# A change to a kernel

A Trainium2 kernel in Tile. Each change is traced through the code before it is run; then its result is given, and at the end why.

## The inputs

From the reference program:

~~~python
D_MODEL = 1024
BATCH = 1
SEQ = 256
DEPTH = 2
HEAD_DIM = 64
A_HEADS = 8
B_HEADS = 4
C_HEADS = 4
A_WIDTH = A_HEADS * HEAD_DIM
B_WIDTH = B_HEADS * HEAD_DIM
C_WIDTH = C_HEADS * HEAD_DIM
MIX_WIDTH = A_WIDTH + B_WIDTH + C_WIDTH
MOBA_BLOCK = 256
MOBA_TOPK = 3
MOBA_QCHUNK = 128
RET_CHUNK = 256
MLSTM_CHUNK = 128
PAD_MULT = 256
CONV_K = 4
RMS_EPS = 1e-6
HEAD_NORM_EPS = 1e-5
ROPE_BASE = 10000.0
SPLIT_SIZES = [A_WIDTH] * 4 + [B_WIDTH] * 4 + [C_WIDTH] * 5 + [C_HEADS, C_HEADS]
N_IN = sum(SPLIT_SIZES)
DEPTH_2 = 1
GRID_W = 64
D_MIX = D_MODEL
N_Q_HEADS = 8
N_KV_HEADS = 2
GQA_GROUP = N_Q_HEADS // N_KV_HEADS
ATTN_W = N_Q_HEADS * HEAD_DIM
KV_W = N_KV_HEADS * HEAD_DIM
LRU_W = D_MIX - ATTN_W
LRU_BLOCKS = 8
LRU_BW = LRU_W // LRU_BLOCKS
LRU_C = 8.0
CONV_W = 4
CONV_PAD_L = 2
ROPE_THETA = 10000.0
ROPE_HALF = HEAD_DIM // 2
Q_BLOCK = 128
N_EXPERTS = 32
TOP_K = 4
D_FF = D_MODEL
SWIGLU_ALPHA = 1.702
SWIGLU_LIMIT = 7.0
MOE_BLOCK = 256
NORM_EPS = 1e-5
def setup_inputs(seed=0):
    out = dict(first_inputs(seed))
    for name, value in second_inputs(seed + 1).items():
        if name != "x":
            out[name + "_2"] = value
    return out
def setup_inputs(seed=0):
    import zlib
    import numpy as np
    out = dict(_drawn_inputs(seed))
    spreads = {}
    factors = {'b_gate_2': 8.0, 'b_up_2': 24.172, 'b_down_2': 8.0}
    for name, (base, spread) in spreads.items():
        noise = np.random.default_rng([zlib.crc32(name.encode()), seed]).standard_normal(out[name].shape)
        drawn = base * np.exp(spread * noise) if base else spread * noise
        out[name] = __import__('jax').numpy.asarray(drawn.astype(out[name].dtype))
    for name, factor in factors.items():
        out[name] = (out[name] * factor).astype(out[name].dtype)
    return out
~~~

## The kernel

This version passes the check below. Parts that the changes do not touch are left out, as marked.

~~~python
from collections import deque
from contextlib import ExitStack
import numpy as np
import concourse.bass as bass
import concourse.tile as tile
from concourse import mybir
F32 = mybir.dt.float32
F32R = mybir.dt.float32r
I32 = mybir.dt.int32
AF = mybir.ActivationFunctionType
OP = mybir.AluOpType
AX = mybir.AxisListType
NEG = -1e30
CAP = 64
LOOK = 3
def _cols(v):
    return np.asarray(v).reshape(-1, 128).T
def _col_layout():
# ... lines 19 to 25 stand in the diff
    return at, off
COLS, NCOLS = _col_layout()
ROWS = {"final": (0, 1024), "final2": (1024, 1024), "gb0": (2048, 8), "gb1": (2056, 8), "qg": (2064, 64),
        "kg": (2128, 64), "br": (2192, 32)}
NROWS = 2224
CST = {}
def _constants():
    f = np.float32
    p = np.arange(128)
    parts = []
    def add(name, a):
        a = np.asarray(a, f).reshape(128, -1)
        CST[name] = (sum(b.shape[1] for b in parts), a.shape[1])
        parts.append(a)
    add("ident", np.eye(128))
    slopes = np.exp2(f(-8.0) * np.arange(1, 9, dtype=f) / f(8)).astype(f)
    def bias(q, k):
        d = q[:, None] - k[None, :]
        b = -(slopes[None, :, None] * d[:, None, :].astype(f))
        return np.where(d[:, None, :] >= 0, b, f(NEG))
    add("abias", np.concatenate([bias(p, p), bias(p + 128, np.arange(256))], axis=2))
    lg = np.log(f(1) - np.exp2(f(-5) - np.arange(4, dtype=f))).astype(f)
    def decay(k, q):
        d = q[None, :] - k[:, None]
        e = np.exp(lg[None, :, None] * np.maximum(d, 0)[:, None, :].astype(f)) * f(0.125)
        return np.where(d[:, None, :] >= 0, e, f(0))
    add("decay", np.concatenate([decay(p, np.arange(256)), decay(p + 128, p + 128)], axis=2))
    add("mask", np.concatenate([np.where(p[:, None] > p[None, :], f(1e30), f(0)), np.zeros((128, 128), f)], axis=1))
    pos = (np.arange(2)[None, :] * 128 + p[:, None]).astype(f)
    th = (f(1) / (f(10000.0) ** np.linspace(0, 1, 32, dtype=f))).astype(f)
    ang = pos[:, :, None] * th
    add("rcos", np.concatenate([np.cos(ang), np.cos(ang)], axis=2))
    add("rsin", np.concatenate([-np.sin(ang), np.sin(ang)], axis=2))
    inv = (f(10000.0) ** (-np.arange(16, dtype=f) / f(16))).astype(f)
    rc = [np.floor(pos / 64)[:, :, None] * inv, (pos % 64)[:, :, None] * inv]
    add("ccos", np.concatenate([np.cos(a) for a in rc for _ in range(2)], axis=2))
    add("csin", np.concatenate([s * np.sin(a) for a in rc for s in (-1, 1)], axis=2))
    add("before", (p[:, None] < p[None, :]))
    add("slot", np.tile(np.arange(64), 2)[None, :] + np.zeros((128, 1)))
    add("owner", np.where(p[:, None] // 64 == p[None, :] // 64, p[:, None] % 32, -1))
    return np.ascontiguousarray(np.concatenate(parts, axis=1), dtype=f)
# ... lines 67 to 71 left out
def _prep(i):
    a = {k: np.asarray(v) for k, v in i.items()}
    z = {}
    def tiles(w, c, n):
        return np.ascontiguousarray(w[:, c:c + n].reshape(2, 4, 128, n).transpose(0, 2, 1, 3).reshape(2, 128, 4 * n))
    for l in range(2):
        for name, c, n in SEC1:
            z[f"w{l}_{name}"] = tiles(a["w_in"][l], c, n)
# ... lines 80 to 82 left out
    heads = np.concatenate([np.arange(64) + 64 * h for h in (0, 4, 1, 5, 2, 6, 3, 7)])
# ... lines 84 to 87 left out
    for name in ("w_gate_2", "w_up_2", "w_down_2"):
        w = a[name][0].reshape(32, 4, 2, 128, 1024).transpose(0, 1, 3, 2, 4)
        z[name] = np.ascontiguousarray(w).reshape(32, 4, 128, 2048)
    z["w_router"] = a["w_router_2"][0].reshape(8, 128, 32).transpose(1, 0, 2).reshape(128, 256)
    bd = np.zeros((128, 2, 2, 4, 128), np.float32)
# ... lines 93 to 97 left out
    b = np.stack([a["b_gate_2"][0], a["b_up_2"][0]], axis=1).reshape(32, 2, 2, 512).transpose(2, 0, 1, 3)
    z["bias"] = np.stack([b, b], axis=1).reshape(128, 1024)
    z["b_down"] = a["b_down_2"][0][:, :768].reshape(32, 3, 256).transpose(1, 0, 2).reshape(96, 256)
    z["b_down_end"] = a["b_down_2"][0][:, 768:].reshape(32, 2, 128).transpose(1, 0, 2).reshape(64, 128)
    c = np.zeros((128, NCOLS), np.float32)
    def put(name, v, off=0):
        v = _cols(v)
        c[:, COLS[name][0] + off:COLS[name][0] + off + v.shape[1]] = v
    for l in range(2):
        put(f"norm{l}", a["norm_w"][l])
        put(f"y{l}", a["ret_norm_w"][l])
        put(f"y{l}", a["mlstm_norm_w"][l], 2)
        put(f"cw{l}", a["conv_w"][l])
        put(f"cb{l}", a["conv_b"][l])
    put("n1g", a["norm1_g_2"][0])
    put("final", a["final_norm_w"])
    put("cw2", a["conv_w_2"][0])
    put("cb2", a["conv_b_2"][0])
    put("ba", a["lru_ba_2"][0])
    put("bi", a["lru_bi_2"][0])
    put("lam", a["lru_lam_2"][0])
# ... lines 119 to 124 stand in the diff
    z["x"] = np.ascontiguousarray(a["x"].reshape(2, 128, 1024).transpose(1, 0, 2))
    z["const"] = CONST
    return {k: np.ascontiguousarray(v) for k, v in z.items()}
class _Chains:
    def __init__(self):
        self.now, self.chains = 0, []
    def add(self, *steps, after=None):
        if after is not None and after in self.chains:
            after[0].extend(steps)
            return after
        self.chains.append([deque(steps), self.now + steps[0][0]])
        return self.chains[-1]
# ... lines 137 to 154 left out
def _build(tc, T, out):
    nc = tc.nc
    V, S, G, PE = nc.vector, nc.scalar, nc.gpsimd, nc.tensor
    ctx = ExitStack()
    keep = ctx.enter_context(tc.tile_pool(name="keep", bufs=1))
    small = ctx.enter_context(tc.tile_pool(name="small", bufs=2))
    big = ctx.enter_context(tc.tile_pool(name="big", bufs=1))
    def slot(i, dt=F32):
        return big.tile([128, 2048], dt, name=f"s{i}")
    order, seq = [], []
    def sections(prefix, secs, pairs):
        for n, _, c in secs:
            for h in range(2):
                seq.extend([(len(order), 0), (len(order), 1)])
                order.append((f"{prefix}_{n}", h, c))
        at = {}
        for p in pairs:
            h = p // 4
            for c in range(2):
                if (c, h) not in at:
                    at[c, h] = len(order)
                    order.append((f"{prefix}_o{c}", h, 512))
                seq.append((at[c, h], p % 4 // 2))
# ... lines 178 to 185 left out
    def give(*slots):
        free.extend(slots)
        while free and nxt[0] < len(order):
            name, ix, n = order[nxt[0]]
            i = free.popleft()
            t = slot(i)
            m = 2 if nxt[0] == 0 else 4
            for o in range(0, 4, m):
                nc.sync.dma_start(t[:, o * n:(o + m) * n], T[name][ix][:, o * n:(o + m) * n])
            loaded[nxt[0]] = (t, i)
            nxt[0] += 1
    def release(i):
        give(loaded.pop(i)[1])
    x = keep.tile([128, 2, 1024], F32, name="x")
    cst = keep.tile([128, 512], F32, name="cst")
    cols = keep.tile([128, NCOLS], F32, name="cols")
    nc.scalar.dma_start(cst[:, :128], T["const"][:, CST["ident"][0]:CST["ident"][0] + 128])
    for hf in range(2):
        nc.sync.dma_start(x[:, hf, :], T["x"][:, hf, :])
    nc.scalar.dma_start(cols, T["cols"])
    ident, before, slots, owner = (cst[:, o:o + 128] for o in range(0, 512, 128))
    give(0, 1, 2, 3)
# ... lines 208 to 210 left out
    def col(name, j, n=1):
        return cols[:, COLS[name][0] + j:COLS[name][0] + j + n]
    def load_const(d, name):
        o, n = CST[name]
        nc.sync.dma_start(d, T["const"][:, o:o + n])
    def load_row(d, name, q=None):
        o, n = ROWS[name]
        (q or nc.scalar).dma_start(d, T["rows"][0:1, o:o + n].to_broadcast([128, n]))
    def sm(name, *shape, dt=F32, bufs=None):
        return small.tile([128, *shape], dt, name=name, bufs=bufs or 2)
    def rsqrt(y, v, n, room=None):
        i, t = room or (sm("rs_i", 20, dt=I32)[:, :n], sm("rs_t", 20)[:, :n])
        V.tensor_scalar(i, v.bitcast(I32), 1, None, op0=OP.arith_shift_right)
        V.tensor_scalar(y.bitcast(I32), i, -1.0, float(0x5F3759DF), op0=OP.mult, op1=OP.add)
        for _ in range(3):
# ... lines 226 to 228 left out
    def rstd(y, ss, n, width, eps):
        v = sm("ms", 20)[:, :n]
        V.tensor_scalar(v, ss, 1.0 / width, eps, op0=OP.mult, op1=OP.add)
        rsqrt(y, v, n)
    def log1p(y, n):
        s, s2, p = (sm(f"l1_{k}", 8)[:, :n] for k in range(3))
        V.tensor_scalar(s, y, 2.0, None, op0=OP.add)
        V.reciprocal(s, s)
        V.tensor_tensor(s, s, y, op=OP.mult)
        V.tensor_tensor(s2, s, s, op=OP.mult)
# ... lines 239 to 241 left out
        V.scalar_tensor_tensor(p, p, 1.0, s, op0=OP.add, op1=OP.mult)
        V.tensor_scalar(p, p, 2.0, None, op0=OP.mult)
# ... lines 244 to 250 left out
    ps = p1.enter_context(tc.tile_pool(name="ps", bufs=1, space=bass.MemoryType.PSUM))
    mid = p1.enter_context(tc.tile_pool(name="mid", bufs=2))
    def bank(tag, bufs=1):
        return ps.tile([128, 512], F32, name=tag, bufs=bufs)
    npj = [0]
    def pj(s=None):
        npj[0] += 1
        return bank("pj" + (s or "ab"[(npj[0] - 1) // 2 % 2]), 2)
    def sc():
        return bank("sc", 2)
    def two(t):
        return t.rearrange("p (a b) -> p a b", a=2)
# ... lines 263 to 266 left out
    def split_chunk():
# ... lines 268 to 270 left out
        t = slot(4 + pos[0] % (LOOK + 1), F32R).rearrange("p (a k c) -> p a k c", a=2, k=2)
# ... lines 272 to 276 left out
        if eh == "A":
            S.activation(h, w, AF.Copy)
        else:
            V.tensor_copy(h, w)
        (V if el == "V" else G).tensor_tensor(lo, w, h.bitcast(F32), op=OP.subtract)
# ... lines 282 to 290 left out
    def mm3(d, ah, al, bh, bl, start, stop):
        PE.matmul(d, ah, bh, start=start, stop=False, skip_group_check=True)
        PE.matmul(d, ah, bl, start=False, stop=False, skip_group_check=True)
        PE.matmul(d, al, bh, start=False, stop=stop, skip_group_check=True)
    def sec_tok(a, n=512, s=None):
        t = [pj(s), pj(s)]
        for c in range(4):
            h, lo = next_chunk()
            for k in range(2):
                kt = 2 * c + k
                for hf in range(2):
                    q = slice(128 * hf, 128 * hf + 128)
                    mm3(t[hf][:, :n], a[0][:, kt, q], a[1][:, kt, q], h[:, k, :], lo[:, k, :], kt == 0, kt == 7)
                todo.turn()
        return t
    def sec_feat(a, s=None):
        t = [pj(s), pj(s)]
        for c in range(4):
            h, lo = next_chunk()
            for k in range(2):
                kt = 2 * c + k
                for fb in range(4):
                    f = slice(128 * fb, 128 * fb + 128)
                    d = t[fb // 2][:, 256 * (fb % 2):256 * (fb % 2) + 256]
                    mm3(d, h[:, k, f], lo[:, k, f], a[0][:, kt, :], a[1][:, kt, :], kt == 0 and fb % 2 == 0, kt == 7)
                todo.turn()
        return [two(v) for v in t]
    def split_T(t, dst, kt, g):
        S.activation(dst[0][:, kt, :], t, AF.Copy, scale=g)
        V.scalar_tensor_tensor(dst[1][:, kt, :], t, g, dst[0][:, kt, :].bitcast(F32), op0=OP.mult, op1=OP.subtract)
    def to_T(src, dst, kt, gain):
        t = two(bank("tr"))
        for i in range(2):
            for hf in range(2):
                PE.transpose(t[:, i, 128 * hf:128 * hf + 128], src(kt + i, hf), ident)
        for i in range(2):
            split_T(t[:, i, :], dst, kt + i, gain(kt + i) if gain else 1.0)
    def parts(i):
        return [slot(i + k, F32R).rearrange("p (k t) -> p k t", k=8) for k in range(2)]
    last = [None]
    def x_T(hf, t=None):
        if t is None:
            t = [two(bank("tr")), two(bank("pv")), two(sc()), two(sc())]
        for kt in range(8):
            last[0] = PE.transpose(t[kt // 2][:, kt % 2, 128 * hf:128 * hf + 128], x[:, hf, 128 * kt:128 * kt + 128], ident)
        return t
    def x_stats(eps, junk, bc=True, on_act=False):
        ss, r, rh = sm("ss", 2), sm("rr", 2), sm("rh", 2)
        for hf in range(2):
            sum_sq(ss[:, hf:hf + 1], x[:, hf, :], junk[:, hf, :], hf or on_act)
        rstd(r, ss, 2, 1024, eps)
        V.tensor_scalar(rh, r, 0.5, None, op0=OP.mult)
        if bc:
            spread(r)
        return r, rh
    def spread(r):
        def step():
            t = bank("tr")
            for hf in range(2):
                PE.matmul(t[:, 128 * hf:128 * hf + 128], r[:, hf:hf + 1].to_broadcast([128, 128]), ident, start=True, stop=True)
            S.activation(rbc, t[:, 0:256], AF.Copy)
        todo.add((3, step))
    def out_proj(yT, pairs):
        t = [[pj(), pj()] for _ in range(2)]
# ... lines 355 to 366 left out
        for hf in range(2):
# ... lines 368 to 372 left out
        for hf in range(2):
# ... lines 374 to 377 left out
        t = mid.tile([128, 512], F32, name="th")[:, :src.shape[-1]]
        S.activation(t, src, AF.Tanh, scale=0.5)
        V.scalar_tensor_tensor(dst, t, 1.0, src, op0=OP.add, op1=OP.mult)
    def gate2(dst, src, r):
        t = mid.tile([128, 512], F32, name="t2")[:, :src.shape[-1]]
        S.activation(t, src, AF.Copy, scale=r)
        silu2(dst, t)
    def head_norm(y, gate, dst):
        v, g = (u.rearrange("p a (h d) -> p (a h) d", d=64) for u in (y, gate))
        st = {}
        def centre():
# ... lines 389 to 392 left out
            st["sq"] = mid.tile([128, 512], F32, name="t2")
            S.activation(st["sq"], y.rearrange("p a b -> p (a b)"), AF.Square)
        def scale():
# ... lines 396 to 399 left out
        def gated():
            V.scalar_tensor_tensor(dst, y, 0.5, gate, op0=OP.mult, op1=OP.mult)
        return [(1, centre), (2, scale), (3, gated)]
    s21, s22, s23 = slot(21), slot(22), slot(23)
# ... lines 404 to 419 left out
    def hybrid(l, xt):
        hT, yT = parts(8), parts(10)
        for kt in range(8):
# ... lines 423 to 427 left out
        four = lambda v: v.rearrange("p (a b) -> p a b", a=4)
        t13, t14, t15, t16, t17, t18 = (slot(i) for i in range(13, 19))
# ... lines 430 to 441 left out
        st = {}
# ... lines 443 to 573 left out
        for hf in range(2):
# ... lines 575 to 586 left out
        for hf in range(2):
# ... lines 588 to 595 left out
        for hf in range(2):
# ... lines 597 to 608 left out
        todo.add((2, c_last), after=c_sc)
        st["b_T"] = todo.add((3, lambda: b_T(0)), (1, lambda: b_T(1)))
        t = sec_tok(hT)
        for hf in range(2):
# ... lines 613 to 628 left out
        t = sec_tok(hT)
        for hf in range(2):
            gate2(gA[:, hf, :], t[hf], r[:, hf:hf + 1])
        t = sec_tok(hT)
        todo.flush()
        for hf in range(2):
            S.activation(av[:, hf, :], t[hf], AF.Copy, scale=r[:, hf:hf + 1])
        todo.add((2, lambda: a_mix(0)), (1, lambda: a_mix(1)), (3, lambda: to_T(ysrc, yT, 0, None)), (1, lambda: to_T(ysrc, yT, 2, None)))
        out_proj(yT, PAIRS1)
    def mixer(xt):
        hT, yT = parts(8), parts(10)
        gain = sm("gain", 8, bufs=1)
        V.tensor_tensor(gain, col("n1g", 0, 8), col("final", 0, 8), op=OP.mult)
        for kt in range(8):
            split_T(xt[kt // 2][:, kt % 2, :], hT, kt, gain[:, kt:kt + 1])
        r = two_norms()
        y = two(slot(12))
        four = lambda v: v.rearrange("p (a b) -> p a b", a=4)
        flat = lambda v: v.rearrange("p a b -> p (a b)")
        t13, t14, t15, t16, t17, t18, t21, t22, t23 = (slot(i) for i in (13, 14, 15, 16, 17, 18, 21, 22, 23))
        cx, xc = four(t13[:, 0:1024]), four(t13[:, 1024:2048])
        pT = [t14[:, 1024 * k:1024 * k + 1024].rearrange("p (h q) -> p h q", h=8) for k in range(2)]
        aT, va = t15[:, 0:1280].rearrange("p (a b) -> p a b", a=5), two(t15[:, 1280:1536])
        ct, sn = (t15[:, o:o + 256].rearrange("p (j a d) -> p j a d", j=2, a=2) for o in (1536, 1792))
        gl = two(t16[:, 0:1024])
        hs = [four(t16[:, 1024:2048]), four(t18[:, 0:1024])]
        qk = two(t17[:, 0:1280])
        cc, cs = two(t17[:, 1280:1408]), two(t17[:, 1408:1536])
        la = [four(t18[:, 1024:2048]), four(t22[:, 1024:2048])]
        li = [four(t22[:, 0:1024]), four(t23[:, 0:1024])]
        lt = [four(t23[:, 1024:2048]), four(t17[:, 0:1024])]
        lw = t21.rearrange("p (d g b f) -> p d g b f", d=2, g=2, b=4)
        nc.scalar.dma_start(t21, T["lru_w"])
        load_const(flat(cc), "ccos")
        load_const(flat(cs), "csin")
        lam, hb = sm("lam", 3, 8, bufs=1), sm("hb", 2, 8, bufs=1)
        l, m4 = col("lam", 0, 8), lam[:, 1, :]
        V.scalar_tensor_tensor(lam[:, 0, :], l, -1.0, l, op0=OP.mult, op1=OP.max)
        S.activation(lam[:, 0, :], lam[:, 0, :], AF.Exp, scale=-1.0)
        p = log1p(lam[:, 0, :], 8)
        V.tensor_scalar(m4, l, -1.0, 0.0, op0=OP.mult, op1=OP.max)
        V.tensor_tensor(m4, m4, p, op=OP.add)
        V.tensor_scalar(m4, m4, 4.0, None, op0=OP.mult)
        V.tensor_scalar(lam[:, 2, :], m4, -1.0, None, op0=OP.mult)
        V.tensor_scalar(hb[:, 0, :], col("ba", 0, 8), 0.5, None, op0=OP.mult)
        V.tensor_scalar(hb[:, 1, :], col("bi", 0, 8), 0.5, None, op0=OP.mult)
        for j, g in enumerate(("qg", "kg")):
            gr = t17[:, 1536 + 64 * j:1600 + 64 * j]
            load_row(gr, g)
            G.tensor_tensor(ct[:, j], cc, gr[:, None, :].to_broadcast([128, 2, 64]), op=OP.mult)
            for c in range(0, 64, 16):
                o = c + 16 if c % 32 == 0 else c - 16
                G.tensor_tensor(sn[:, j, :, c:c + 16], cs[:, :, c:c + 16], gr[:, None, o:o + 16].to_broadcast([128, 2, 16]),
                                op=OP.mult)
        st = {}
        def conv(b):
            w = lambda j: col("cw2", 4 * j + b)
            V.tensor_scalar(xc[:, b, :], cx[:, b, :], w(2), col("cb2", b), op0=OP.mult, op1=OP.add)
            for j, d, c in ((0, slice(2, 256), slice(0, 254)), (1, slice(1, 256), slice(0, 255)), (3, slice(0, 255), slice(1, 256))):
                V.scalar_tensor_tensor(xc[:, b, d], cx[:, b, c], w(j), xc[:, b, d], op0=OP.mult, op1=OP.add)
        def gate_pre(d, b):
            t = two(pj("b"))
            for g in range(2):
                PE.matmul(t[:, g, :], lw[:, d, g, b, :], xc[:, b, :], start=True, stop=True)
            j = 4 * d + b
            a, i, tt = la[d][:, b, :], li[d][:, b, :], lt[d][:, b, :]
            S.activation(a, t[:, 0, :], AF.Tanh, scale=0.5, bias=hb[:, 0, j:j + 1])
            S.activation(i, t[:, 1, :], AF.Tanh, scale=0.5, bias=hb[:, 1, j:j + 1])
            S.activation(tt, a, AF.Tanh, scale=lam[:, 1, j:j + 1], bias=lam[:, 1, j:j + 1])
            S.activation(a, a, AF.Exp, scale=lam[:, 2, j:j + 1], bias=lam[:, 2, j:j + 1])
        def scan_in(d):
            a, i, tt, q = flat(la[d]), flat(li[d]), flat(lt[d]), flat(hs[d])
            V.scalar_tensor_tensor(i, i, 1.0, flat(xc), op0=OP.add, op1=OP.mult)
            G.tensor_tensor(q, a, a, op=OP.mult)
            V.scalar_tensor_tensor(tt, q, 1.0, tt, op0=OP.add, op1=OP.mult)
            S.activation(tt, tt, AF.Sqrt, scale=0.25)
            (V if d else G).tensor_tensor(i, i, tt, op=OP.mult)
        def scan(d):
            for b in range(4):
                o = slice(None, None, -1) if d else slice(None)
                V.tensor_tensor_scan(hs[d][:, b, o], la[d][:, b, o], li[d][:, b, o], 0.0, OP.mult, OP.add)
        qn = sm("qn", 2, 10, bufs=1)
        def rope():
            v, (s1, o) = qk.rearrange("p a (h d) -> p a h d", d=64), (two(u[:, 0:1280]) for u in (flat(y), t14))
            ss, sq = sm("qs", 2, 10, bufs=1), t14[:, 1280:1920]
# ... lines 714 to 716 left out
            for hf in range(2):
                for j, h0, n in ((0, 0, 8), (1, 8, 2)):
                    h = slice(h0, h0 + n)
                    V.tensor_tensor(heads(s1[:, hf, :])[:, h, :], v[:, hf, h, :], ct[:, j, hf, :][:, None, :].to_broadcast([128, n, 64]),
# ... lines 721 to 723 left out
                    for b in range(2):
                        V.tensor_tensor(o4[:, :, :, b, :], v4[:, :, :, 1 - b, :], s4[:, None, :, b, :].to_broadcast([128, n, 2, 16]),
# ... lines 726 to 728 left out
            for hf in range(2):
                k = v[:, hf, 8:10, :]
                V.tensor_tensor(k, k, qn[:, hf, 8:10, None].to_broadcast([128, 2, 64]), op=OP.mult)
        def rope_T(blocks):
            t = bank("tr")
            for i, b in enumerate(blocks):
                for hf in range(2):
                    o = 256 * i + 128 * hf
                    PE.transpose(t[:, o:o + 128], qk[:, hf, 128 * b:128 * b + 128], ident)
            n = len(blocks)
            S.activation(aT[:, blocks[0]:blocks[0] + n, :], t[:, :256 * n].rearrange("p (a b) -> p a b", b=256), AF.Copy,
                         scale=0.125 if blocks[0] < 4 else 1.0)
        def scores(hf, g):
            pr = mid.tile([128, 4, 256], F32, name="apr")
            mx, su = sm("amx", 4), sm("asum", 4, bufs=4)
            st["pr", hf, g], st["sum", hf, g] = pr, su
            for b in range(2):
                t, p = sc(), slice(64 * b, 64 * b + 64)
                for i in range(2):
                    PE.matmul(t[:, 256 * i:256 * i + 256], aT[p, 2 * g + i, 128 * hf:128 * hf + 128], aT[p, 4, :],
                              start=True, stop=True)
                V.tensor_reduce(mx[:, b::2], two(t), axis=AX.X, op=OP.max, negate=True)
                V.tensor_tensor(mx[:, b::2], mx[:, b::2], qn[:, hf, 4 * g + b:4 * g + 4:2], op=OP.mult)
                for i in range(2):
                    j = 2 * i + b
                    S.activation(pr[:, j, :], t[:, 256 * i:256 * i + 256], AF.Exp, bias=mx[:, j:j + 1],
                                 scale=qn[:, hf, 4 * g + j:4 * g + j + 1], accum_out=su[:, j:j + 1])
        def trans(hf, g, kb):
            t = bank("tr")
            for j in range(4):
                PE.transpose(t[:, 128 * j:128 * j + 128], st["pr", hf, g][:, j, 128 * kb:128 * kb + 128], ident)
# ... lines 760 to 762 left out
            else:
                S.activation(d, t, AF.Copy)
        def mixed(hf):
            t = bank("pv")
            q = sm("arec", 8)
            for g in range(2):
                V.reciprocal(q[:, 4 * g:4 * g + 4], st["sum", hf, g])
                for j in range(4):
                    b = j % 2
                    h = 4 * b + 2 * g + j // 2
                    for kb in range(2):
                        PE.matmul(t[:, 64 * h:64 * h + 64], pT[kb][:, 4 * g + j, :], va[:, kb, 64 * b:64 * b + 64],
                                  start=kb == 0, stop=kb == 1)
            for b in range(2):
                V.tensor_tensor(heads(y[:, hf, 256 * b:256 * b + 256]), heads(t[:, 256 * b:256 * b + 256]),
                                q[:, b::2][:, :, None].to_broadcast([128, 4, 64]), op=OP.mult)
        def out_norm(c):
            ss, q = sm("oss", 2), sm(f"orr{c}", 2, bufs=1)
            jk = t13 if c else flat(mid.tile([128, 4, 256], F32, name="apr"))
# ... lines 782 to 784 left out
            st["norm", c] = q
        ysrc = lambda kt, hf: y[:, hf, 128 * kt:128 * kt + 128]
        og = lambda kt: col("og", kt)
        rb = rbc[:, None, :].to_broadcast([128, 2, 256])
        def s_lx():
            t = sec_feat(hT, "b")
            for i in range(2):
                V.tensor_tensor(cx[:, 2 * i:2 * i + 2, :], t[i], rb, op=OP.mult)
        def s_q():
            t = sec_tok(hT, s="b")
            for hf in range(2):
                S.activation(qk[:, hf, 0:512], t[hf], AF.Copy, scale=r[:, hf:hf + 1])
        def s_kv():
            t = sec_tok(hT, 256, "a")
            for hf in range(2):
                S.activation(qk[:, hf, 512:640], t[hf][:, 0:128], AF.Copy, scale=r[:, hf:hf + 1])
                S.activation(va[:, hf, :], t[hf][:, 128:256], AF.Copy, scale=r[:, hf:hf + 1])
        def s_lg():
            t = sec_tok(hT, s="a")
            for hf in range(2):
                g = gl[:, hf, :]
                u, z = (mid.tile([128, 512], F32, name=n) for n in ("t2", "th"))
                S.activation(z, t[hf], AF.Copy, scale=r[:, hf:hf + 1])
# ... lines 808 to 810 left out
                S.activation(u, u, AF.Tanh, scale=0.7978845608028654)
                V.scalar_tensor_tensor(g, u, 1.0, z, op0=OP.add, op1=OP.mult)
        def lru_out(hf):
            t = bank("pv")
            for b in range(4):
                PE.transpose(t[:, 128 * b:128 * b + 128], hs[0][:, b, 128 * hf:128 * hf + 128], ident)
# ... lines 817 to 825 left out
        for hf, order in ((0, ((0, 0), (0, 1), (1, 0), (1, 1))), (1, ((0, 0), (1, 0), (1, 1), (0, 1)))):
# ... lines 827 to 832 left out
        to_T(ysrc, yT, 2, og)
        to_T(ysrc, yT, 0, og)
# ... lines 835 to 849 left out
        to_T(ysrc, yT, 4, og)
        to_T(ysrc, yT, 6, og)
        give(8, 9)
        give(13, 15, 16, 17, 18, 21)
        for c in (PAIRS2[0] // 4, PAIRS2[2] // 4):
            t = [[pj(), pj()] for _ in range(2)]
            for p in (4 * c, 4 * c + 2):
                w = [next_chunk(), next_chunk()]
                for hf in range(2):
                    q = slice(128 * hf, 128 * hf + 128)
                    for o in range(2):
                        h, lo = w[o]
                        for k in range(2):
                            mm3(t[o][hf], yT[0][:, p + k, q], yT[1][:, p + k, q], h[:, k, :], lo[:, k, :],
                                p + k == 4 * c, p + k == 4 * c + 3)
            for hf in range(2):
# ... lines 866 to 872 stand in the diff
        ss, v, q = (sm(n, 4, bufs=1) for n in ("ss4", "v4", "r4"))
        for hf in range(2):
            V.tensor_tensor(u[:, hf, :], x[:, hf, :], fg, op=OP.mult)
            S.activation(junk, x[:, hf, :], AF.Square, accum_out=ss[:, hf:hf + 1])
            S.activation(junk, u[:, hf, :], AF.Square, accum_out=ss[:, 2 + hf:3 + hf])
        V.tensor_scalar(v[:, 0:2], ss[:, 0:2], 1.0 / 1024, 1e-6, op0=OP.mult, op1=OP.add)
        V.tensor_scalar(v[:, 2:4], ss[:, 2:4], 1.0 / 1024, None, op0=OP.mult)
        V.scalar_tensor_tensor(v[:, 2:4], v[:, 0:2], 1e-5, v[:, 2:4], op0=OP.mult, op1=OP.add)
        rsqrt(q, v, 4)
        for hf in range(2):
            V.tensor_scalar(x[:, hf, :], u[:, hf, :], q[:, hf:hf + 1], None, op0=OP.mult)
        spread(q[:, 2:4])
        return q[:, 2:4]
    def busy(ins, n, t):
        with tc.issue_after(ins.ins) if ins else ExitStack():
            for _ in range(n):
                PE.matmul(t[:, 0:128], one[:, 0:128], one[:, 0:128], start=True, stop=True)
    for l in range(2):
        if not l:
            busy(None, 6, bank("pjb", 2))
        t = x_T(0)
        x_T(1, t)
        if not l:
            busy(last[0], 8, bank("pjb", 2))
        hybrid(l, t)
    t = x_T(0)
    x_T(1, t)
    mixer(t)
# ... lines 901 to 922 stand in the diff
        lg, mr = (t14[:, o:o + 72].rearrange("p (a b) -> p a b", a=2) for o in (1568, 1640))
        mask, m8, sel, nv = (t14[:, o:o + n].rearrange("p (a b) -> p a b", a=2)
# ... lines 925 to 932 stand in the diff
            t = two(tt[kt // 2])[:, kt % 2, :]
            if kt % 2:
                V.tensor_scalar(xT[:, kt, :], t, col("n2g", kt), None, op0=OP.mult)
# ... lines 936 to 942 stand in the diff
                ins = PE.matmul(t[:, 32 * hf:32 * hf + 32], xT[:, kt, 128 * hf:128 * hf + 128], wr.rearrange("p (k e) -> p k e", k=8)[:, kt, :],
                          start=kt == 0, stop=kt == 7)
            busy(ins, 8 if hf else 4, bank("cb", 2))
        for k in range(4):
            V.memset(lg[:, :, 32 + k:33 + k], NEG * (k + 1))
            V.memset(sel[:, :, 4 + k:5 + k], NEG * (k + 1))
        for hf in range(2):
            V.scalar_tensor_tensor(lg[:, hf, 0:32], t[:, 32 * hf:32 * hf + 32], r[:, hf:hf + 1], br, op0=OP.mult, op1=OP.add)
            V.max(m8[:, hf, :], lg[:, hf, 0:32])
            V.tensor_copy(sel[:, hf, 0:4], m8[:, hf, 0:4])
            V.match_replace(mr[:, hf, :], sel[:, hf, :], lg[:, hf, :], 100.0 * NEG)
            V.tensor_tensor(mask[:, hf, :], mr[:, hf, 0:32], lg[:, hf, 0:32], op=OP.not_equal)
            V.tensor_scalar(nv[:, hf, 0:1], m8[:, hf, 0:1], -1.0, None, op0=OP.mult)
            S.activation(gates[:, hf, :], lg[:, hf, 0:32], AF.Exp, bias=nv[:, hf, 0:1])
            V.scalar_tensor_tensor(gates[:, hf, :], gates[:, hf, :], 1.0, mask[:, hf, :], op0=OP.mult, op1=OP.mult,
                                   accum_out=nv[:, hf, 1:2])
            V.reciprocal(nv[:, hf, 1:2], nv[:, hf, 1:2])
            V.tensor_scalar(gates[:, hf, :], gates[:, hf, :], nv[:, hf, 1:2], None, op0=OP.mult)
        t = bank("u")
        PE.matmul(t[:, 0:32], before, mask[:, 0, :], start=True, stop=True)
        PE.matmul(t[:, 32:64], one[:, 0:128], mask[:, 0, :], start=True, stop=False)
        PE.matmul(t[:, 32:64], before, mask[:, 1, :], start=False, stop=True)
        for hf in range(2):
            ins = PE.matmul(t[0:1, 64:96], one[:, 0:1], mask[:, hf, :], start=hf == 0, stop=hf == 1)
        busy(ins, 4, bank("cb", 2))
        V.scalar_tensor_tensor(rank, mask, -1000.0, t[:, 0:64].rearrange("p (a b) -> p a b", a=2), op0=OP.mult, op1=OP.add)
        V.tensor_scalar(rank, rank, 1000.0, None, op0=OP.add)
# ... lines 970 to 976 stand in the diff
        V.tensor_copy(one[0:96, :], t[0:96, 0:256])
        for q, w, o in ((0, rbc, 0), (1, rbc, 256), (2, rbc, 512), (0, b_down, 768), (1, b_down, 896)):
            p, n = slice(32 * q, 32 * q + 32), w.shape[-1]
            t = bank("cb", 2)
            for hf in range(2):
                PE.matmul(t[:, n * hf:n * hf + n], one[p, 128 * hf:128 * hf + 128], w[p, :], start=True, stop=True)
            d = x[:, :, o:o + n]
            V.tensor_tensor(d, d, two(t[:, 0:2 * n]), op=OP.add)
# ... lines 985 to 1041 stand in the diff
    def up(e, xT, w, label=None):
        tt, own = [], ew.tile([128, 128], F32R, name="own")
        V.tensor_scalar(own, owner, float(e), None, op0=OP.is_equal)
        for m, tag in ((0, "g"), (1, "u")):
            t = bank(tag)
            tt.append(t)
            last[0] = product(t, xT, w[4 * m:4 * m + 4], mid=lambda: PE.matmul(t, own, bias[:, 512 * m:512 * m + 512], start=False, stop=False,
                                                                     skip_group_check=True))
            if label and not m:
                foresee(label, last[0])
        return tt
    def gated(tt, gm, h):
        V.tensor_scalar(gm, tt[0], 7.0, None, op0=OP.min)
        S.activation(th, gm, AF.Tanh, scale=0.851)
# ... lines 1056 to 1135 stand in the diff
    load_row(fr, "final2")
    junk, ss, v, rr, ri, rt = t23[:, 1024:1536], *(t23[:, o:o + 4] for o in range(1536, 1556, 4))
    for hf in range(2):
        for c in range(2):
            d, o = x[:, hf, 512 * c:512 * c + 512], ss[:, 2 * hf + c:2 * hf + c + 1]
            S.activation(junk, d, AF.Square, accum_out=o)
            V.scalar_tensor_tensor(v[:, hf:hf + 1], o, 1.0 / 1024, v[:, hf:hf + 1] if c else eps, op0=OP.mult, op1=OP.add)
            G.tensor_tensor(xh[:, hf, 512 * c:512 * c + 512], d, fr[:, 512 * c:512 * c + 512], op=OP.mult)
    for hf in range(2):
        r, i, q = (a[:, hf:hf + 1] for a in (rr, ri, rt))
        rsqrt(r, v[:, hf:hf + 1], 1, (i.bitcast(I32), q))
        a, b = xh[:, hf, 0:512], xh[:, hf, 512:1024]
        S.activation(a, a, AF.Copy, scale=r)
        V.tensor_scalar(b, b, r, None, op0=OP.mult)
        nc.sync.dma_start(out[0, 128 * hf:128 * hf + 128, :], xh[:, hf, :])
# ... lines 1151 to 1163 left out
~~~

## The check

Each version is built for the chip and then run in the instruction-level simulator with its race detector on. The run must end, and the outputs must be finite and agree with the reference within bounds. A version can fail by a data race, a semaphore race, a deadlock, NaN or inf, wrong values, a read of memory that it has not written, or a refusal by the build. The simulator fills memory that was never written with NaN and refuses most reads of bytes that still belong to an earlier tile. Tile gives a tile its slot at its first write; tiles of one tag take their slots in the order in which the code first writes them, while other ready work may be reordered; a deadlock over slots is found when the kernel is built.

## Change 1, to the kernel above

~~~diff
--- before.py
+++ after.py
@@ -19,7 +19,7 @@
     at, off = {}, 0
     for name, n in (
         ("norm0", 8), ("norm1", 8), ("y0", 4), ("y1", 4), ("cw0", 16), ("cw1", 16), ("cb0", 4), ("cb1", 4),
-        ("n1g", 8), ("final", 8), ("cw2", 16), ("cb2", 4), ("ba", 8), ("bi", 8), ("lam", 8), ("og", 8), ("n2g", 8),
+        ("slotp", 1), ("n1g", 8), ("final", 8), ("cw2", 16), ("cb2", 4), ("ba", 8), ("bi", 8), ("lam", 8), ("og", 8), ("n2g", 8),
     ):
         at[name] = (off, n)
         off += n
@@ -119,6 +119,7 @@
     put("og", a["attn_out_g_2"][0])
     put("og", a["lru_out_g_2"][0], 4)
     put("n2g", a["norm2_g_2"][0])
+    put("slotp", np.arange(128) % 64)
     z["cols"] = c
     z["rows"] = np.concatenate([a["final_norm_w"], a["final_g_2"], a["gate_bias"][0], a["gate_bias"][1],
                                 a["q_norm_g_2"][0], a["k_norm_g_2"][0], a["b_router_2"][0]])[None, :]
@@ -866,7 +867,7 @@
                 for o in range(2):
                     d = x[:, hf, 512 * o:512 * o + 512]
                     V.scalar_tensor_tensor(d, t[o][hf], st["norm", c][:, hf:hf + 1], d, op0=OP.mult, op1=OP.add)
-        give(4, 5, 6, 7, 11)
+        give(4, 5, 6, 7)
     def two_norms():
         u, fg, junk = two(slot(12)), slot(23)[:, 0:1024], slot(23)[:, 1024:2048]
         load_row(fg, "final")
@@ -901,22 +902,20 @@
     p1.close()
     ps = ctx.enter_context(tc.tile_pool(name="pm", bufs=1, space=bass.MemoryType.PSUM))
     ew = ctx.enter_context(tc.tile_pool(name="ew", bufs=1))
-    t22, t23 = slot(22), slot(23)
-    xh = slot(12).rearrange("p (a b) -> p a b", a=2)
     bias = ew.tile([128, 1024], F32R, name="bias")
-    xg, th = t22[:, 0:512], t22[:, 512:1024]
-    more_h = [t22[:, 1024:1536], t22[:, 1536:2048], ew.tile([128, 512], F32, name="more")]
-    ys, xTs = ([t23[:, o + 512 * k:o + 512 * k + 512] for k in range(2)] for o in (0, 1024))
+    more_h = [ew.tile([128, 512], F32, name=f"more{j}") for j in range(3)]
     nc.scalar.dma_start(rbc[0:96, :], T["b_down"])
     gates, rank = (sm(n, 2, 32, bufs=1) for n in ("gates", "rank"))
     count = small.tile([1, 32], I32, name="count", bufs=1)
+    xp = [slot(i, F32R).rearrange("p (a b) -> p a b", a=2) for i in (12, 23)]
     t14 = slot(14)
     def split_bias():
-        b = t14[:, 256:1280]
-        nc.scalar.dma_start(b, T["bias"])
-        S.activation(bias, b, AF.Copy)
-        for p in (slice(32, 64), slice(96, 128)):
-            V.tensor_tensor(bias[p], b[p], bias[p].bitcast(F32), op=OP.subtract)
+        for k in range(2):
+            b, d = more_h[1 + k], bias[:, 512 * k:512 * k + 512]
+            nc.scalar.dma_start(b, T["bias"][:, 512 * k:512 * k + 512])
+            S.activation(d, b, AF.Copy)
+            for p in (slice(32, 64), slice(96, 128)):
+                V.tensor_tensor(d[p], b[p], d[p].bitcast(F32), op=OP.subtract)
     def router():
         xT = slot(10).rearrange("p (k t) -> p k t", k=8)
         wr, br = t14[:, 0:256], t14[:, 1536:1568]
@@ -925,8 +924,8 @@
                              for o, n in ((1712, 64), (1776, 16), (1792, 16), (1808, 4)))
         nc.scalar.dma_start(wr, T["w_router"])
         load_row(br, "br")
-        r, _ = x_stats(1e-5, xh, False, True)
-        tt = [bank(n) for n in ("xg", "tr", "st", "y")]
+        r, _ = x_stats(1e-5, two(slot(22)), False, True)
+        tt = [bank(n) for n in ("pk", "tr", "st", "y")]
         x_T(0, [two(t) for t in tt])
         x_T(1, [two(t) for t in tt])
         for kt in range(8):
@@ -936,7 +935,9 @@
             else:
                 S.activation(xT[:, kt, :], t, AF.Copy, scale=col("n2g", kt))
         for hf in range(2):
-            V.tensor_scalar(xh[:, hf, :], x[:, hf, :], r[:, hf:hf + 1], None, op0=OP.mult)
+            S.activation(xp[0][:, hf, :], x[:, hf, :], AF.Copy, scale=r[:, hf:hf + 1])
+            V.scalar_tensor_tensor(xp[1][:, hf, :], x[:, hf, :], r[:, hf:hf + 1], xp[0][:, hf, :].bitcast(F32),
+                                   op0=OP.mult, op1=OP.subtract)
         t = bank("g")
         for hf in range(2):
             for kt in range(8):
@@ -970,7 +971,7 @@
         V.tensor_copy(count, t[0:1, 64:96])
     def last_bias():
         t = bank("tr")
-        gx = ew.tile([128, 2, 192], F32, name="hotw")[:, :, 0:96]
+        gx = ew.tile([128, 2, 96], F32, name="gx")
         V.tensor_copy(gx.rearrange("p a (q e) -> p a q e", q=3), gates[:, :, None, :].to_broadcast([128, 2, 3, 32]))
         for hf in range(2):
             PE.transpose(t[0:96, 128 * hf:128 * hf + 128], gx[:, hf, :], ident)
@@ -985,57 +986,78 @@
     router()
     b_down = before[0:64, :]
     nc.scalar.dma_start(b_down, T["b_down_end"])
-    four = lambda v: v.rearrange("p (c s t) -> p c s t", c=4, s=2)
-    gain = cols[:, COLS["n2g"][0]:COLS["n2g"][0] + 8].rearrange("p (s c) -> p c s", s=2)
-    def ranks(e, j):
-        if not j:
-            return rank[:, :, e]
-        r = sm("rj", 2)
-        V.tensor_scalar(r, rank[:, :, e], -64.0 * j, None, op0=OP.add)
-        return r
-    def pick(e, j):
-        r = ranks(e, j)
-        one_hot = ew.tile([128, 2, 64], F32, name="hot", bufs=2)
-        for hf in range(2):
-            V.tensor_scalar(one_hot[:, hf, :], slots[:, 0:64], r[:, hf:hf + 1], None, op0=OP.is_equal)
-        t = bank("xg")
-        for hf in range(2):
-            for c in range(2):
-                ins = PE.matmul(t[64 * c:64 * c + 64, :], one_hot[:, hf, :], xh[:, hf, 512 * c:512 * c + 512], start=hf == 0, stop=hf == 1)
-        S.activation(xg, t, AF.Copy)
-        if e + j == 0:
-            busy(ins, 2, bank("cb", 2))
+    gain = cols[:, COLS["n2g"][0]:COLS["n2g"][0] + 8]
+    xTs = [slot(i).rearrange("p (k n) -> p k n", k=8) for i in (22, 10)]
+    f11, f14 = slot(11), slot(14, F32R)
+    hid, th, hT, xTm = (f11[:, o:o + 512] for o in range(0, 2048, 512))
+    yp = [f14[:, o:o + 512] for o in (0, 512)]
+    hot = f14[:, 1024:1536].rearrange("p (a e s) -> p a e s", a=2, e=4)
+    back, hotm = f14[:, 1536:1792], f14[:, 1792:2048].rearrange("p (a s) -> p a s", a=2)
+    rT, idr = ew.tile([32, 256], F32R, name="rT"), ew.tile([32, 32], F32R, name="idr")
+    gp = ew.tile([128, 2, 32, 2], F32R, name="gp")
+    hT = hT.rearrange("p (c s t) -> p c s t", c=4, s=2)
+    xTm = xTm.rearrange("p (k n) -> p k n", k=8)
+    def rank_rows():
+        V.tensor_copy(idr, ident[0:32, 0:32])
         t = bank("tr")
-        for c in range(4):
-            PE.transpose(t[:, 128 * c:128 * c + 128], xg[:, 128 * c:128 * c + 128], ident)
-        xT = four(more_h[j - 1] if j else xTs[e % 2])
-        V.tensor_tensor(xT, four(t), gain[:, :, :, None].to_broadcast([128, 4, 2, 64]), op=OP.mult)
-        return xT
-    def place(some, name):
-        wt = ew.tile([128, 2, 192], F32, name="hotw")
-        rr = [ranks(e, j) for e, j in some]
-        for hf in range(2):
-            for k in range(3 if len(some) == 2 else 1):
-                e = some[k % 2][0]
-                n = 64 if len(some) == 2 else 128
-                V.tensor_scalar(wt[:, hf, 64 * k:64 * k + n], slots[:, 0:n], rr[k % 2][:, hf:hf + 1], gates[:, hf, e:e + 1],
-                                op0=OP.is_equal, op1=OP.mult)
+        for hf in range(2):
+            PE.transpose(t[0:32, 128 * hf:128 * hf + 128], rank[:, hf, :], ident)
+        V.tensor_copy(rT, t[0:32, 0:256])
+        for k in range(2):
+            if k:
+                V.tensor_tensor(gp[:, :, :, 1], gates, gp[:, :, :, 0].bitcast(F32), op=OP.subtract)
+            else:
+                V.tensor_copy(gp[:, :, :, 0], gates)
+    def one_hots(b):
+        for hf in range(2):
+            V.tensor_tensor(hot[:, hf], rank[:, hf, 4 * b:4 * b + 4, None].to_broadcast([128, 4, 64]),
+                            slots[:, None, 0:64].to_broadcast([128, 4, 64]), op=OP.is_equal)
+    def one_hot(e, j):
+        r = rank[:, :, e]
+        if j:
+            r = sm("rj", 2)
+            V.tensor_scalar(r, rank[:, :, e], -64.0 * j, None, op0=OP.add)
+        for hf in range(2):
+            V.tensor_scalar(hotm[:, hf, :], slots, r[:, hf:hf + 1], None, op0=OP.is_equal)
+    def places(e, j):
+        one_hot(e, j)
         t = bank("st")
-        for k in range(len(some)):
-            for hf in range(2):
-                PE.transpose(t[:, 256 * k + 128 * hf:256 * k + 128 * hf + 128], wt[:, hf, 64 * k:64 * k + 128], ident)
-        back = ew.tile([128, 256 * len(some)], F32, name=name)
-        V.tensor_copy(back, t[:, 0:256 * len(some)])
-        return back
-    def product(t, a, w, swap=0, mid=None, at=3):
+        PE.matmul(t[:, 0:256], idr[:, e:e + 1].to_broadcast([32, 128]), rT, start=True, stop=True)
+        for hf in range(2):
+            PE.matmul(t[:, 256:258], hotm[:, hf, :], gp[:, hf, e, :], start=hf == 0, stop=hf == 1)
+        g, gs = sm("gj", 1), sm("gs", 2)
+        V.tensor_copy(gs, t[:, 256:258])
+        V.tensor_tensor(g, gs[:, 0:1], gs[:, 1:2], op=OP.add)
+        V.tensor_scalar(back, t[:, 0:256], -64.0 * j, col("slotp", 0), op0=OP.add, op1=OP.is_equal)
+        return g
+    def pick(b, q):
+        t = two(bank("pk"))
+        for i in range(2):
+            kt = 2 * q + i
+            for hf in range(2):
+                for k in range(2):
+                    PE.matmul(t[:, i, :], xp[k][:, hf, 128 * kt:128 * kt + 128], hot[:, hf].rearrange("p e s -> p (e s)"),
+                              start=hf + k == 0, stop=hf + k == 2)
+        for i in range(2):
+            S.activation(xTs[b % 2][:, 2 * q + i, :], t[:, i, :], AF.Copy, scale=gain[:, 2 * q + i:2 * q + i + 1])
+    def pick_more(e, j):
+        one_hot(e, j)
+        t = bank("tr").rearrange("p (k n) -> p k n", k=8)
+        for kt in range(8):
+            for hf in range(2):
+                for k in range(2):
+                    PE.matmul(t[:, kt, :], xp[k][:, hf, 128 * kt:128 * kt + 128], hotm[:, hf, 0:64], start=hf + k == 0, stop=hf + k == 2)
+        V.tensor_tensor(xTm, t, gain[:, :, None].to_broadcast([128, 8, 64]), op=OP.mult)
+        return xTm
+    def product(t, a, w, mid=None, at=3):
         for i in range(4):
             if i == at and mid:
                 mid()
             for k in range(2):
                 kt = 2 * i + k
                 for c in range(2):
-                    o = 64 * (c ^ swap)
-                    ins = PE.matmul(t[o:o + 64, :], a[:, kt % 4, kt // 4, :], w[i][:, 1024 * k + 512 * c:1024 * k + 512 * c + 512],
+                    o = 64 * c
+                    ins = PE.matmul(t[o:o + 64, :], a(kt), w[i][:, 1024 * k + 512 * c:1024 * k + 512 * c + 512],
                               start=kt == 0, stop=kt == 7)
                     last[0] = ins
         return ins
@@ -1056,80 +1078,85 @@
         V.scalar_tensor_tensor(gm, th, 1.0, gm, op0=OP.add, op1=OP.mult)
         V.tensor_scalar(th, tt[1], 7.0, -7.0, op0=OP.min, op1=OP.max)
         V.scalar_tensor_tensor(h, th, 1.0, gm, op0=OP.add, op1=OP.mult)
-    def down(h, w, swap=0, label=None):
+    def down(h, w, g, label=None):
         t = bank("tr")
         for c in range(4):
             PE.transpose(t[:, 128 * c:128 * c + 128], h[:, 128 * c:128 * c + 128], ident)
-        hT = ew.tile([128, 4, 2, 64], F32, name="hT")
-        S.activation(hT, four(t), AF.Copy, scale=0.5)
+        S.activation(hT, t.rearrange("p (c s t) -> p c s t", c=4, s=2), AF.Copy, scale=0.5)
         t = bank("y")
         mid = None
         if label:
             mid = lambda: foresee(label, last[0])
-        ins = product(t, hT, w[8:12], swap, mid, 1)
-        last[0] = ins
-        return t
-    def add(lhs, rhs):
-        for hf in range(2):
-            t = [bank("cb", 2) for _ in range(2)]
+        last[0] = product(t, lambda kt: hT[:, kt % 4, kt // 4, :], w[8:12], mid, 1)
+        S.activation(yp[0], t, AF.Copy, scale=g)
+        V.scalar_tensor_tensor(yp[1], t, g, yp[0].bitcast(F32), op0=OP.mult, op1=OP.subtract)
+    def scatter(hf):
+        t = [bank("cb", 2) for _ in range(2)]
+        for k in range(2):
             for c in range(2):
-                PE.matmul(t[c], lhs(c, hf), rhs(c), start=True, stop=True)
-            for c in range(2):
-                d = x[:, hf, 512 * c:512 * c + 512]
-                V.tensor_tensor(d, d, t[c], op=OP.add)
+                p = slice(64 * c, 64 * c + 64)
+                PE.matmul(t[c], back[p, 128 * hf:128 * hf + 128], yp[k][p, :], start=k == 0, stop=k == 1)
+        for c in range(2):
+            d = x[:, hf, 512 * c:512 * c + 512]
+            V.tensor_tensor(d, d, t[c], op=OP.add)
     def foresee(label, ins):
         with tc.issue_after(ins.ins):
             tc.mark_branch_hint_location(label, hint="LikelyTaken", engines=[mybir.EngineType.PE])
     def more_up(e, w, n, j):
         with tc.If(n > CAP * j, label=f"up{e}_{j}"):
-            gated(up(e, pick(e, j), w), xg, more_h[j - 1])
+            xT = pick_more(e, j)
+            gated(up(e, lambda kt: xT[:, kt, :], w), more_h[j - 1], more_h[j - 1])
             if j < 3:
                 more_up(e, w, n, j + 1)
     def more_down(e, w, n, j):
         with tc.If(n > CAP * j, label=f"down{e}_{j}"):
-            y = more_h[j - 1]
-            t = down(y, w)
-            busy(last[0], 4, bank("cb", 2))
-            S.activation(y, t, AF.Copy)
-            back = place([(e, j)], "backm")
-            half = lambda c: slice(64 * c, 64 * c + 64)
-            add(lambda c, hf: back[half(c), 128 * hf:128 * hf + 128], lambda c: y[half(c), :])
+            if j == 1:
+                scatter(0)
+                scatter(1)
+            g = places(e, j)
+            down(more_h[j - 1], w, g)
             if j < 3:
+                with tc.If(n > CAP * (j + 1)):
+                    scatter(0)
+                    scatter(1)
                 more_down(e, w, n, j + 1)
-    cur = pick(0, 0)
+    one_hots(0)
+    rank_rows()
+    for q in range(4):
+        pick(0, q)
     split_bias()
-    give(10, 14)
-    back = None
-    def add_pair():
-        add(lambda c, hf: back[:, 256 * c + 128 * hf:256 * c + 128 * hf + 128], lambda c: ys[c])
     for e in range(32):
         i0 = nsec + 12 * e
         w = [loaded[i0 + k][0] for k in range(12)]
-        h = ew.tile([128, 512], F32, name="gm")
-        t = up(e, cur, w, f"up{e}_1")
+        b, i = divmod(e, 4)
+        if not i and b < 7:
+            one_hots(b + 1)
+        xT = xTs[b % 2][:, :, 64 * i:64 * i + 64]
+        t = up(e, lambda kt: xT[:, kt, :], w, f"up{e}_1")
         if e == 31:
-            busy(last[0], 4, bank("cb", 2))
-        gated(t, h, h)
-        if e < 31:
-            cur = pick(e + 1, 0)
-        if e % 2:
-            back = place([(e - 1, 0), (e, 0)], "back")
-        elif e:
-            add_pair()
+            busy(last[0], 4, bank("pk"))
+        gated(t, hid, hid)
+        if e:
+            scatter(0)
+        if b < 7:
+            pick(b + 1, i)
+        if e:
+            scatter(1)
         if e == 6:
             last_bias()
+        g = places(e, 0)
         n = nc.values_load(count[0:1, e:e + 1], min_val=0, max_val=256)
         more_up(e, w, n, 1)
         for k in range(8):
             release(i0 + k)
-        t = down(h, w, e % 2, f"down{e}_1")
-        for c, cp in ((0, lambda d, v: S.activation(d, v, AF.Copy)), (1, V.tensor_copy)):
-            p = slice(64 * (c ^ e % 2), 64 * (c ^ e % 2) + 64)
-            cp(ys[c][p, :], t[p, :])
+        down(hid, w, g, f"down{e}_1")
         more_down(e, w, n, 1)
         for k in range(8, 12):
             release(i0 + k)
-    add_pair()
+    for hf in range(2):
+        scatter(hf)
+    t22, t23 = slot(22), slot(23)
+    xh = two(slot(12))
     fr = t22[:, 0:1024]
     eps = t23[:, 1556:1557]
     V.memset(eps, 1e-5)
~~~

### Trace

1. Hunks in order.
   - `_col_layout`: a one-column entry `slotp` before `n1g`; `NCOLS` grows by 1.
   - `_prep`: `put("slotp", np.arange(128) % 64)`.
   - `mixer` end: slot 11 is no longer given to the weights.
   - Set-up: `xg`, `ys`, old `xTs` go; `more0..2` come from `ew`; `xp` takes slots 12 and 23 as F32R; `split_bias` stages through `more1`, `more2`.
   - `router`: junk in slot 22, bank tag `pk` for `xg`, `xp` written as a high and a low part.
   - `last_bias`: own tile `gx`.
   - Dispatch: slots 22, 10 (`xTs`), 11 (`hid, th, hT, xTm`), 14 (`yp, hot, back, hotm`); `rT`, `idr`, `gp`; new `one_hots`, `places`, `pick`, `pick_more`; `product` loses `swap`.
   - Combine: `down` writes `yp`; `scatter` replaces `add`/`place`; main loop and the tail's slots change.

2. Columns. `_cols` turns 128 values into shape (128, 1), and `put` writes `off:off+1`. The named entries before it add to 64, so `slotp` is column 64 and every later name shifts through `COLS`. `gain` reads `COLS["n2g"][0]`. Consistent.

3. Does the weight ring still hold an expert? Printed gives cover 0-3, 4-7, 8-9 and 13, 15, 16, 17, 18, 21, which is 16 slots; whether 19 and 20 join is in left-out lines. Expert e needs `loaded[i0 + k]` for 12 values of k. At e=0, 16 slots hold 12 plus 4 of e=1. Releasing k=0..7 loads 8 more, completing e=1; k=8..11 loads 4 of e=2. At e=31 nothing remains to load, and `give` stops at `len(order)`. No missing key.

4. Slot handovers.
   - Slot 14: `t14` is last read by the rank computation (`mask`) inside `router()`. `split_bias` no longer touches it. `f14` is first written by `one_hots(0)`, afterwards.
   - Slot 10: router's `xT` is last read by the logits matmuls; `xTs[1]` is first written by `pick(1, 0)` at e=0.
   - Slot 22: junk in `x_stats`, then `xTs[0]`.
   - Slot 11: `yT[1]` ends with the output projection; `hid` starts in `gated` at e=0.
   - Slots 12, 23: the mixer's tiles end before `xp`; the tail takes fresh tiles after the loop, and `xp` is last read by `pick_more` at e=31. No old name is used after a new first write.

5. Space. The old `ew` is 4096+2048+1536+1024+2048+2048+2048+1024+512 = 16384 bytes. The new one is 4096+6144+768+512+1024+128+512 = 13184. `gj`, `gs` and one column add little. PSUM tags are pk, tr, st, y, g, u and two of cb: 8 banks.

6. `split_bias`: for k=0, `b = more_h[1]` is filled by DMA, copied into `bias[:, 0:512]`, and the low part replaces partitions 32-63 and 96-127; k=1 uses `more_h[2]`. Both halves are written before `up(0)`. `more0` is first written inside `up{e}_1`; is it read unwritten? `more_down` at j=1 reads it only under the same `n > 64`. Closed.

7. `pick`, index check. The stationary `xp[k][:, hf, 128*kt:...]` is [128 tokens, 128 features]; the moving `hot[:, hf]` is [128, 256]. The output is feature-major for four experts of 64 slots. `start` occurs only at (0,0) and `stop` only at (1,1). The second group i=1 clears the bank's bits, but group i=0 is already complete and its data stay. The old layout `a[:, kt % 4, kt // 4, :]` meant feature 512*(kt//4)+128*(kt%4) = 128*kt; the new one is the same, with `gain[:, kt]`.

8. Trips. Before the loop: `one_hots(0)`, then `pick(0, 0..3)` fills `xTs[0]`. At e=0: `one_hots(1)`, `up` reads `xTs[0][:, :, 0:64]`, `pick(1, 0)` fills kt 0-1 of `xTs[1]`. At e=3 kt 6-7 finish; e=4 reads `xTs[1]`, and `hot` is rewritten after its last pick. At e=13, b=3, i=1: columns 64:128 of `xTs[1]`, `pick(4, 1)` into `xTs[0]`. At e=28..31, b=7: no pick, reads `xTs[1]`, completed at e=27. Every column is written first.

9. `places`. `idr[:, e:e+1]` broadcast against `rT` gives every output partition the rank row of expert e over 256 tokens. Selected tokens have ranks 0..255 and others 1000 or more, so subtracting 0..192 never makes an unselected token fall below 64. Comparing with `slotp` = p % 64 gives the one-hot at partitions 0-63 and again at 64-127. Rank integers stay below 2048, a small significand. `gp` carries gate high and low parts; `hotm` is 128 wide because the constant `slot` tiles 0..63 twice, so g is the gate on both halves. Empty slots get 0 times a finite y.

10. Do the two groups in bank `st` harm each other? The first writes columns 0:256 and is closed; the second's `start` clears bits only, as the Trainium skill's PSUM page says. The first uses 32 rows and the second all 128. That page reports collisions between different row tiles of one tiling mode. Here the second needs row group 0 as well, so it overlaps the first's rows rather than running on a disjoint row tile, and queue order holds. A pair of different tile sizes is not measured there, so a small doubt stays.

11. Operand legality. All new F32R matmuls have both operands F32R: `xp`/`hot`, `xp`/`hotm`, `idr`/`rT`, `hotm`/`gp`, `back`/`yp`. Each is written by an engine into an F32R view. Outputs span 128 partitions; moving widths are 256, 64, 2, 512. The broadcast F32R stationary has step 0; the Trainium skill does not say that a stationary operand may not repeat. PSUM is read only by V and S. `V.tensor_scalar` mixes an immediate with a [P,1] scalar, each an allowed scalar form.

12. `down` and `scatter`. `product` leaves output features 512c.. at partitions 64c... `yp[0]` is the scaled high part, `yp[1]` the remainder. `scatter` contracts `back[p]` with `yp[k][p]` for c=0 and c=1, which are different row tiles (0 and 64). The TensorE page lets such tiles run together, and the PSUM page forbids sharing a bank. `t[0]` and `t[1]` are separate live tiles of `cb`, so the banks differ. Both k parts of one c share a row tile.

13. Is each contribution added exactly once? With n ≤ 64, e's `back`/`yp` are scattered at e+1, before `places(e+1, 0)` overwrites `back` and before `down` overwrites `yp`. With 64 < n ≤ 128, `more_down` at j=1 scatters j=0, then `places(e, 1)` and `down` leave the second part pending. With 128 < n ≤ 192, the `If` at 2 scatters part 1, then part 2 is pending. With n > 192, part 3 is pending. At e=31 the final loop scatters what remains. e=0 skips the initial scatter, so unwritten `yp` is not read.

14. Does `more_up` disturb pending state? It rewrites `hotm`, `xTm`, `th`, `more_h`; `hid`, `back` and the first g survive. g is a `gj` tile read by `down(hid, w, g)` before the next `gj` is written in `more_down`. `gated(..., more_h[j-1], more_h[j-1])` is an elementwise in-place update with aligned addresses.

15. `last_bias` at e=6 overwrites `one`, which afterwards feeds only `busy` in the printed lines. `bank("pk")` at e=31 follows the last `pick` at e=27. The tail's `xh` is fully written by G before it is scaled.

16. Weighing. No printed line shows a fault. The riskiest new accesses are the two groups of different row extent in bank `st`, closed by their overlapping row groups and queue order, and the pending `back`/`yp` across conditionals, closed by the scatter before each `places`. The step-0 F32R stationary is the remaining build risk. The forecast is that the version should pass.

Verdict before the run: it passes the check (chance of passing: 80 in 100).

### Result

The version passed the check. It also gave the right result on a Trainium2 chip.

## Why change 1 passed

A near version deadlocked:

~~~text
DeadlockException: Deadlock detected!
Tile s15_4502 (needed by I-4503, InstDMACopy from kernel.py::195) is waiting for a slot of tag 's15' (without tag= or offset=, a tile's tag is its name) of pool 'big' (bufs=1); all of that tag's slots are held by s15_3792.
Tile s21_4510 (needed by I-4511, InstDMACopy from kernel.py::195) is waiting for a slot of tag 's21' (without tag= or offset=, a tile's tag is its name) of pool 'big' (bufs=1); all of that tag's slots are held by s21_3800.
[cut]
~~~

From that version to this one:

~~~diff
--- before.py
+++ after.py
@@ -868,5 +868,5 @@
                     d = x[:, hf, 512 * o:512 * o + 512]
                     V.scalar_tensor_tensor(d, t[o][hf], st["norm", c][:, hf:hf + 1], d, op0=OP.mult, op1=OP.add)
-        give(4, 5, 6, 7, 11)
+        give(4, 5, 6, 7)
     def two_norms():
         u, fg, junk = two(slot(12)), slot(23)[:, 0:1024], slot(23)[:, 1024:2048]
~~~

The place that could most easily have broken is slot 11. The pool `big` has `bufs=1`, and `f11 = slot(11)` supplies `hid`, `th`, `hT` and `xTm`. One tile is therefore first written by `gated(t, hid, hid)` at e=0 and read by `down(hid, w, g, ...)` up to e=31. It can never share the ring that `give` and `release` refill.

`give(4, 5, 6, 7)` keeps it out. The near version had `give(4, 5, 6, 7, 11)`, which put a weight tile in slot 11 before `f11`. If that chunk is read only after `gated` at e=0, `f11` waits for it while its reader depends on `f11`. If it is read sooner, its `release` queues another weight DMA for slot 11, which waits for `f11` until the last expert's read of it, although an expert whose work comes no later than that read needs the weights.

The message names `s15` and `s21`, both wanted by InstDMACopy from the same kernel line and held by earlier tiles. The rest is cut and `s11` is not printed. These are likely weight loads stalled by the cycle. The single changed line ties the deadlock to slot 11.

The rule comes from the code (`bufs=1`) and from the message: a tag's only slot must be released before its next tile is written.

The trace in hindsight. Step 4 decided it, with step 1's note that slot 11 is no longer given; no step said what giving it would do, and step 16 ranked other accesses as riskiest. Step 15 is false: "afterwards feeds only `busy`". The five-pass loop of `last_bias` reads `one[p, ...]` straight after `V.tensor_copy(one[0:96, :], ...)`, as intended. Step 1 omits the removed `give(10, 14)`, needed because `xTs` and `f14` keep those slots. The ring count of 16 in step 3 rested on left-out lines for slots 19 and 20. The chip run settles, for this kernel, the doubts about mixed row extents in bank `st` and the step-0 stationary.

To carry over. When a change turns a slot of a `bufs=1` ring into a tile that lives across the whole loop, check that every `give` naming that slot has gone, since a later load into it waits until the loop's last read.
